# A change to a kernel

A Trainium2 kernel in Tile. Each change is traced through the code before it is run; then its result is given, and at the end why.

## The inputs

From the reference program:

~~~python
D_MODEL = 1024
BATCH = 1
SEQ = 512
DEPTH = 1
HEAD_DIM = 64
N_DIFF_HEADS = (D_MODEL // 2) // (2 * HEAD_DIM)
N_DIL_HEADS = (D_MODEL // 2) // HEAD_DIM
DIFF_WIDTH = N_DIFF_HEADS * 2 * HEAD_DIM
DIL_WIDTH = N_DIL_HEADS * HEAD_DIM
MIX_WIDTH = DIFF_WIDTH + DIL_WIDTH
D_FF = 256 * ((8 * D_MODEL // 3 + 255) // 256)
DILATED_CONFIGS = ((128, 1), (512, 4), (2048, 16))
NUM_BUCKETS = 32
MAX_DISTANCE = 2048
N_BIAS_COLS = 2 * N_DIFF_HEADS + N_DIL_HEADS
Q_BLOCK = 128
EPS = 1e-6
kernel_name = 'hybrid_diffattn_dilated_macaron'
_drawn_inputs = setup_inputs
def setup_inputs(seed: int = 0) -> dict:
    key = jax.random.key(seed)
    ks = jax.random.split(key, 20)
    f32 = jnp.float32
    nrm = lambda k, shape, scale: jax.random.normal(k, shape, f32) * scale
    gain = lambda k, shape: 1.0 + 0.05 * jax.random.normal(k, shape, f32)
    return {
        'x': jax.random.normal(ks[0], (BATCH, SEQ, D_MODEL), f32),
        'ffn1_norm': gain(ks[1], (DEPTH, D_MODEL)),
        'ffn1_w_gate': nrm(ks[2], (DEPTH, D_MODEL, D_FF), D_MODEL ** -0.5),
        'ffn1_w_up': nrm(ks[3], (DEPTH, D_MODEL, D_FF), D_MODEL ** -0.5),
        'ffn1_w_down': nrm(ks[4], (DEPTH, D_FF, D_MODEL), D_FF ** -0.5),
        'mix_norm': gain(ks[5], (DEPTH, D_MODEL)),
        'w_in': nrm(ks[6], (DEPTH, D_MODEL, 3 * MIX_WIDTH), D_MODEL ** -0.5),
        'lambda_q1': nrm(ks[7], (DEPTH, HEAD_DIM), 0.1),
        'lambda_k1': nrm(ks[8], (DEPTH, HEAD_DIM), 0.1),
        'lambda_q2': nrm(ks[9], (DEPTH, HEAD_DIM), 0.1),
        'lambda_k2': nrm(ks[10], (DEPTH, HEAD_DIM), 0.1),
        'subln_gain': gain(ks[11], (DEPTH, 2 * HEAD_DIM)),
        'w_out': nrm(ks[12], (DEPTH, MIX_WIDTH, D_MODEL), MIX_WIDTH ** -0.5),
        'ffn2_norm': gain(ks[13], (DEPTH, D_MODEL)),
        'ffn2_w_gate': nrm(ks[14], (DEPTH, D_MODEL, D_FF), D_MODEL ** -0.5),
        'ffn2_w_up': nrm(ks[15], (DEPTH, D_MODEL, D_FF), D_MODEL ** -0.5),
        'ffn2_w_down': nrm(ks[16], (DEPTH, D_FF, D_MODEL), D_FF ** -0.5),
        'rel_bias': nrm(ks[17], (NUM_BUCKETS, N_BIAS_COLS), 0.3),
        'final_norm': gain(ks[18], (D_MODEL,)),
    }
def setup_inputs(seed=0):
    import zlib
    import numpy as np
    out = dict(_drawn_inputs(seed))
    spreads = {}
    factors = {'lambda_k1': 25.056,
     'lambda_q2': 27.944,
     'lambda_k2': 42.028,
     'ffn2_norm': 3.125,
     'lambda_q1': 8.0,
     'mix_norm': 3.91}
    for name, (base, spread) in spreads.items():
        noise = np.random.default_rng([zlib.crc32(name.encode()), seed]).standard_normal(out[name].shape)
        drawn = base * np.exp(spread * noise) if base else spread * noise
        out[name] = __import__('jax').numpy.asarray(drawn.astype(out[name].dtype))
    for name, factor in factors.items():
        out[name] = (out[name] * factor).astype(out[name].dtype)
    return out
~~~

## The kernel

This version passes the check below.

~~~python
import math
from contextlib import ExitStack
import numpy as np
import concourse.bacc as _bacc
import concourse.bass as bass
import concourse.tile as _tile
from concourse import mybir
from concourse._compat import with_exitstack
from concourse.bass_utils import run_bass_kernel_spmd as _run
from concourse.masks import make_identity
F32 = mybir.dt.float32
F32R = mybir.dt.float32r
I32 = mybir.dt.int32
AF = mybir.ActivationFunctionType
ALU = mybir.AluOpType
AX = mybir.AxisListType
P = 128
S = 512
D = 1024
FF = 2816
KD = D // P
JF = FF // P
HD = 64
NQ = S // P
EPS = 1e-6
LAM0 = 0.8 - 0.6 * math.exp(-0.3 * 0)
NB = 32
MAXD = 2048
RL = 640
BIG = 1.0e30
LAM_MAX = 1.0e30
F32_MAX = 3.4028234e38
PSUM = bass.MemoryType.PSUM
DRAM = bass.MemoryType.DRAM
OFF = [0, 128, 384, 768]
@with_exitstack
def tile_macaron(ctx: ExitStack, tc, xT, wgu1, wd1, wqk, wv, wo, wgu2, wd2,
                 smalls, lams, relb, onehot, addc, out):
    nc = tc.nc
    V, A, G, T = nc.vector, nc.scalar, nc.gpsimd, nc.tensor
    cp = ctx.enter_context(tc.tile_pool(name="cp", bufs=1))
    sl = ctx.enter_context(tc.tile_pool(name="sl", bufs=1))
    wp = ctx.enter_context(tc.tile_pool(name="wp", bufs=3))
    tp = ctx.enter_context(tc.tile_pool(name="tp", bufs=2))
    sp = ctx.enter_context(tc.tile_pool(name="sp", bufs=4))
    pp = ctx.enter_context(tc.tile_pool(name="pp", bufs=4, space=PSUM))
    dp = ctx.enter_context(tc.tile_pool(name="dp", bufs=1, space=DRAM))
    def slot(i, nm, dt=F32):
        return sl.tile([P, S], dt, tag=f"slot{i}", name=nm)
    def mm_bank(nm):
        return pp.tile([P, S], F32, tag="mm", name=nm, bufs=4)
    x = [cp.tile([P, S], F32, tag=f"x{k}", name=f"x{k}") for k in range(KD)]
    xh = [cp.tile([P, S], F32R, tag=f"xh{k}", name=f"xh{k}") for k in range(KD)]
    xl = [cp.tile([P, S], F32R, tag=f"xl{k}", name=f"xl{k}") for k in range(KD)]
    sq = cp.tile([P, S], F32, tag="sq", name="sq")
    sm = cp.tile([P, 4 * KD + 1], F32, tag="sm", name="sm")
    def load_w(src, nm, n=1024):
        raw = wp.tile([P, 1024], F32, tag="raw", name=f"raw_{nm}")
        nc.sync.dma_start(raw[:, :n], src)
        h = wp.tile([P, 1024], F32R, tag="wh", name=f"wh_{nm}")
        l = wp.tile([P, 1024], F32R, tag="wl", name=f"wl_{nm}")
        return raw, h, l
    def split_w(raw, h, l, a, b):
        A.copy(h[:, a:b], raw[:, a:b])
        V.tensor_tensor(l[:, a:b], raw[:, a:b], h[:, a:b].bitcast(F32), op=ALU.subtract)
    def get_w(src, nm, n=1024):
        raw, h, l = load_w(src, nm, n)
        split_w(raw, h, l, 0, n)
        return h, l
    def mm3(po, wh, wl, mh, ml, first, last):
        T.matmul(po, wh, mh, start=first, stop=False)
        T.matmul(po, wh, ml, start=False, stop=False)
        T.matmul(po, wl, mh, start=False, stop=last)
    def split_x(k, norm):
        g = sm[:, norm * KD + k:norm * KD + k + 1]
        A.activation(xh[k][:], x[k][:], AF.Copy, scale=g)
        V.scalar_tensor_tensor(xl[k][:], x[k][:], g, xh[k][:].bitcast(F32),
                               op0=ALU.mult, op1=ALU.subtract)
    def square_x(k):
        if k == 0:
            A.activation(sq[:], x[k][:], AF.Square)
        else:
            t = tp.tile([P, S], F32, tag="ob", name=f"sqt{k}")
            A.activation(t[:], x[k][:], AF.Square)
            G.tensor_tensor(sq[:], sq[:], t[:], op=ALU.add)
    def rsqrt_small(v, n, nm):
        yi = sp.tile([P, n], I32, tag=f"yi{n}", name=f"yi_{nm}")
        V.tensor_single_scalar(yi[:], v.bitcast(I32), 1, op=ALU.logical_shift_right)
        V.tensor_scalar(yi[:], yi[:], -1.0, float(0x5F3759DF), op0=ALU.mult, op1=ALU.add)
        y = yi[:].bitcast(F32)
        t = sp.tile([P, n], F32, tag=f"yt{n}", name=f"yt_{nm}")
        for _ in range(3):
            V.scalar_tensor_tensor(t[:], y, -0.5, y, op0=ALU.mult, op1=ALU.mult)
            V.tensor_tensor(t[:], t[:], v, op=ALU.mult)
            V.scalar_tensor_tensor(y, t[:], 1.5, y, op0=ALU.add, op1=ALU.mult)
        return y
    def rstd(nm):
        ps = pp.tile([P, S], F32, tag="s", name=f"st_{nm}", bufs=2)
        for i in range(NQ):
            T.matmul(ps[:, i:i + 1], sq[:, i * P:(i + 1) * P], ones_d[:, 0:1],
                     start=True, stop=True)
        v = sp.tile([P, NQ], F32, tag="nv", name=f"nv_{nm}")
        V.tensor_scalar_add(v[:], ps[:, :NQ], EPS)
        y = rsqrt_small(v[:], NQ, nm)
        col = sp.tile([P, NQ], F32, tag="rcol", name=f"rcol_{nm}")
        V.tensor_copy(col[:], y)
        dg_ = tp.tile([P, S], F32, tag="ptb", name=f"dg_{nm}")
        dg = dg_[:].rearrange("p (i q) -> p i q", i=NQ)
        for i in range(NQ):
            V.tensor_scalar_mul(dg[:, i, :], ident[:], col[:, i:i + 1])
        pb = pp.tile([P, S], F32, tag="s", name=f"bc_{nm}", bufs=2)
        T.matmul(pb[:], ones_m[:], dg_[:], start=True, stop=True)
        bc = cp.tile([P, S], F32, tag="rbc", name=f"rbc_{nm}")
        V.tensor_copy(bc[:], pb[:])
        return bc, col
    def ffn(wgu, wd, bc_fn, nm, first=None):
        ah, al = [], []
        bc = None
        for j in range(JF):
            pg = mm_bank(f"pg{nm}{j}")
            pu = mm_bank(f"pu{nm}{j}")
            for hf in range(2):
                if j == 0 and first is not None:
                    wh, wl = first(hf)
                else:
                    wh, wl = get_w(wgu[j, hf], f"gu{nm}{j}_{hf}")
                for kk in range(4):
                    k = hf * 4 + kk
                    for c, pt in ((0, pg), (1, pu)):
                        o = kk * 256 + c * P
                        mm3(pt[:], wh[:, o:o + P], wl[:, o:o + P], xh[k][:], xl[k][:],
                            k == 0, k == KD - 1)
            if bc is None:
                bc, _ = bc_fn()
            t1 = tp.tile([P, S], F32, tag="ptb", name=f"t1{nm}{j}")
            V.tensor_tensor(t1[:], pg[:], bc[:], op=ALU.mult)
            A.activation(t1[:], t1[:], AF.Silu)
            t2 = tp.tile([P, S], F32, tag="ob", name=f"t2{nm}{j}")
            V.tensor_tensor(t2[:], pu[:], bc[:], op=ALU.mult)
            V.tensor_tensor(t2[:], t2[:], t1[:], op=ALU.mult)
            h = slot(j, f"ah{nm}{j}", F32R)
            l = slot(JF + j, f"al{nm}{j}", F32R)
            A.copy(h[:], t2[:])
            V.tensor_tensor(l[:], t2[:], h[:].bitcast(F32), op=ALU.subtract)
            ah.append(h)
            al.append(l)
        for m in range(KD):
            po = mm_bank(f"pd{nm}{m}")
            for c0 in range(0, JF, 8):
                n = min(8, JF - c0)
                wh, wl = get_w(wd[m, :, c0 * P:(c0 + n) * P], f"d{nm}{m}_{c0}", n * P)
                for kk in range(n):
                    k = c0 + kk
                    o = kk * P
                    mm3(po[:], wh[:, o:o + P], wl[:, o:o + P], ah[k][:], al[k][:],
                        k == 0, k == JF - 1)
            V.scalar_tensor_tensor(x[m][:], po[:], 0.5, x[m][:], op0=ALU.mult, op1=ALU.add)
            yield m
    nc.scalar.dma_start(sm[:], smalls)
    firsts = []
    for hf in range(2):
        raw = wp.tile([P, 1024], F32, tag="raw", name=f"raw_f{hf}")
        h = wp.tile([P, 1024], F32R, tag="wh", name=f"wh_f{hf}")
        l = wp.tile([P, 1024], F32R, tag="wl", name=f"wl_f{hf}")
        for kk in range(4):
            k = hf * 4 + kk
            nc.sync.dma_start(x[k][:], xT[k * P:(k + 1) * P, :])
            nc.sync.dma_start(raw[:, kk * 256:(kk + 1) * 256], wgu1[0, hf, :, kk * 256:(kk + 1) * 256])
            split_x(k, 0)
            split_w(raw, h, l, kk * 256, (kk + 1) * 256)
        firsts.append((h, l))
    ident = cp.tile([P, P], F32, tag="ident", name="ident")
    make_identity(nc, ident)
    ones_m = cp.tile([P, P], F32, tag="ones", name="ones_m")
    G.memset(ones_m[:], 1.0)
    ones_d = cp.tile([P, 1], F32, tag="onesd", name="ones_d")
    G.memset(ones_d[:], 1.0 / D)
    for k in range(KD):
        square_x(k)
    for m in ffn(wgu1, wd1, lambda: rstd("n1"), "a", first=lambda hf: firsts[hf]):
        split_x(m, 1)
        square_x(m)
    oh = tp.tile([P, 1280], F32, tag="pr0", name="oh")[:NB, :RL]
    nc.scalar.dma_start(oh, onehot)
    rb = sp.tile([NB, 16], F32, tag="rb", name="rb", bufs=1)
    nc.scalar.dma_start(rb[:], relb)
    ac = tp.tile([P, 1280], F32, tag="pr1", name="ac")[:16, :RL]
    nc.scalar.dma_start(ac, addc)
    bv = tp.tile([P, 1280], F32, tag="pr0", name="bv")[:16, :RL]
    for c0 in (0, 320):
        pb = pp.tile([P, S], F32, tag="s", name=f"pbias{c0}", bufs=2)
        T.matmul(pb[:16, :320], rb[:], oh[:, c0:c0 + 320], start=True, stop=True)
        V.tensor_tensor(bv[:, c0:c0 + 320], ac[:, c0:c0 + 320], pb[:16, :320], op=ALU.subtract)
    dt_ = dp.tile([16, P, RL], F32, name="bias_rows")
    nc.scalar.dma_start(dt_[:], bv.rearrange("h (o r) -> h o r", o=1).to_broadcast([16, P, RL]))
    def strip(h, i):
        b = slot(8 + i, f"strip{h}")
        ap = dt_[h, 0:1, :]
        nc.sync.dma_start(b[:], bass.AP(tensor=ap.tensor, offset=ap.offset + P - 1,
                                        ap=[[RL - 1, P], [1, S]]))
        return b
    lt = tp.tile([P, S], F32, tag="ob", name="lt")[:, :4 * HD].rearrange("p (a d) -> p a d", a=4)
    nc.scalar.dma_start(lt.rearrange("p a d -> p (a d)"), lams.to_broadcast([P, 4 * HD]))
    lp = tp.tile([P, S], F32, tag="ob", name="lp")[:, :2 * HD].rearrange("p (a d) -> p a d", a=2)
    V.tensor_tensor(lp, lt[:, 0:2, :], lt[:, 2:4, :], op=ALU.mult)
    ls = sp.tile([P, 2], F32, tag="ls", name="ls", bufs=1)
    V.reduce_sum(ls[:], lp, axis=AX.X)
    A.activation(ls[:], ls[:], AF.Exp)
    nlam = sp.tile([P, 1], F32, tag="nlam", name="nlam", bufs=1)
    V.tensor_tensor(nlam[:], ls[:, 1:2], ls[:, 0:1], op=ALU.subtract)
    V.tensor_scalar_add(nlam[:], nlam[:], -LAM0)
    keep = sp.tile([P, 1], F32, tag="keep", name="keep", bufs=1)
    V.tensor_tensor(keep[:], nlam[:], nlam[:], op=ALU.subtract)
    V.tensor_scalar(nlam[:], nlam[:], LAM_MAX, -LAM_MAX, op0=ALU.min, op1=ALU.max)
    V.tensor_tensor(nlam[:], nlam[:], keep[:], op=ALU.add)
    kap = sp.tile([P, 1], F32, tag="kap", name="kap", bufs=1)
    V.tensor_scalar_mul(kap[:], nlam[:], -1.0)
    V.tensor_tensor(kap[:], kap[:], nlam[:], op=ALU.max)
    V.tensor_scalar_max(kap[:], kap[:], 1.0)
    V.reciprocal(kap[:], kap[:])
    kap_eps = sp.tile([P, 1], F32, tag="kape", name="kap_eps", bufs=1)
    V.tensor_scalar(kap_eps[:], kap[:], EPS, kap[:], op0=ALU.mult, op1=ALU.mult)
    kap_top = sp.tile([P, 1], F32, tag="kapt", name="kap_top", bufs=1)
    V.tensor_scalar(kap_top[:], kap[:], F32_MAX, kap[:], op0=ALU.mult, op1=ALU.mult)
    sub8 = sp.tile([P, 1], F32, tag="sub8", name="sub8", bufs=1)
    V.tensor_scalar_mul(sub8[:], sm[:, 4 * KD:4 * KD + 1], 1.0 - LAM0)
    bc_m = {}
    def mix_stats():
        if not bc_m:
            bc_m["bc"], bc_m["col"] = rstd("n2")
    vt = [[None] * NQ for _ in range(2)]
    def proj_v(vi):
        ps = [mm_bank(f"pv{vi}{i}") for i in range(NQ)]
        for c in range(4):
            wh, wl = get_w(wv[vi, :, c * 1024:(c + 1) * 1024], f"v{vi}{c}")
            for kk in range(2):
                k = 2 * c + kk
                o = kk * S
                for i in range(NQ):
                    xs = slice(i * P, (i + 1) * P)
                    T.matmul(ps[i][:], xh[k][:, xs], wh[:, o:o + S], start=k == 0, stop=False)
                    T.matmul(ps[i][:], xl[k][:, xs], wh[:, o:o + S], start=False, stop=False)
                    T.matmul(ps[i][:], xh[k][:, xs], wl[:, o:o + S], start=False, stop=k == KD - 1)
        for i in range(NQ):
            v = slot(vi * 4 + i, f"v{vi}{i}")
            A.activation(v[:], ps[i][:], AF.Copy, scale=bc_m["col"][:, i:i + 1])
            vt[vi][i] = v
    qk = {}
    def proj_qk(u):
        pq = mm_bank(f"pq{u}")
        pk = mm_bank(f"pk{u}")
        for hf in range(2):
            wh, wl = get_w(wqk[u, hf], f"qk{u}{hf}")
            for kk in range(4):
                k = hf * 4 + kk
                for c, pt in ((0, pq), (1, pk)):
                    o = kk * 256 + c * P
                    mm3(pt[:], wh[:, o:o + P], wl[:, o:o + P], xh[k][:], xl[k][:],
                        k == 0, k == KD - 1)
        mix_stats()
        bc = bc_m["bc"]
        b0 = 28 + (u % 2) * 8
        tq = slot(b0, f"tq{u}")
        V.scalar_tensor_tensor(tq[:], pq[:], -(HD ** -0.5), bc[:], op0=ALU.mult, op1=ALU.mult)
        tk = slot(b0 + 1, f"tk{u}")
        V.tensor_tensor(tk[:], pk[:], bc[:], op=ALU.mult)
        q0 = slot(b0 + 2, f"q0{u}", F32R)
        q1 = slot(b0 + 3, f"q1{u}", F32R)
        k0 = slot(b0 + 4, f"k0{u}", F32R)
        k1 = slot(b0 + 5, f"k1{u}", F32R)
        kl = slot(b0 + 6, f"kl{u}", F32R)
        lo, hi = slice(0, 64), slice(64, 128)
        A.copy(q0[lo, :], tq[lo, :])
        V.tensor_tensor(q0[hi, :], tq[lo, :], q0[lo, :].bitcast(F32), op=ALU.subtract)
        A.copy(k0[lo, :], tk[lo, :])
        A.copy(k0[hi, :], tk[lo, :])
        V.tensor_tensor(kl[lo, :], tk[lo, :], k0[lo, :].bitcast(F32), op=ALU.subtract)
        A.copy(q1[hi, :], tq[hi, :])
        V.tensor_tensor(q1[lo, :], tq[hi, :], q1[hi, :].bitcast(F32), op=ALU.subtract)
        A.copy(k1[hi, :], tk[hi, :])
        A.copy(k1[lo, :], tk[hi, :])
        V.tensor_tensor(kl[hi, :], tk[hi, :], k1[hi, :].bitcast(F32), op=ALU.subtract)
        qk[u] = (q0, q1, k0, k1, kl)
    mh, ml = [], []
    def attention(u):
        q0, q1, k0, k1, kl = qk[u]
        diff = u < 4
        st = [strip(2 * u + m, (u % 2) * 2 + m) for m in range(2)]
        pr = [tp.tile([P, 1280], F32, tag=f"pr{m}", name=f"pr{u}{m}") for m in range(2)]
        mx = sp.tile([P, 2, NQ], F32, tag="mx", name=f"mx{u}")
        lsum = sp.tile([P, 2, NQ], F32, tag="lsum", name=f"ls{u}")
        for m, qs, ks, base in ((0, q0, k0, 0), (1, q1, k1, 64)):
            for i in range(NQ):
                w = (i + 1) * P
                n = max(w, 256)
                ps = pp.tile([P, S], F32, tag="s", name=f"sc{u}{m}{i}", bufs=2)
                qi = slice(i * P, (i + 1) * P)
                T.matmul(ps[:, :n], qs[:, qi], ks[:, :n], start=True, stop=False)
                T.matmul(ps[:, :n], qs[base:base + 64, qi], kl[base:base + 64, :n],
                         start=False, stop=True)
                pi = pr[m][:, OFF[i]:OFF[i] + w]
                V.tensor_tensor_reduce(out=pi, in0=ps[:, :w], in1=st[m][:, S - w:],
                                       op0=ALU.add, op1=ALU.min, scale=1.0, scalar=3.0e38,
                                       accum_out=mx[:, m, i:i + 1])
                A.activation(pi, pi, AF.Exp, scale=-1.0, bias=mx[:, m, i:i + 1],
                             accum_out=lsum[:, m, i:i + 1])
        rl = sp.tile([P, 2, NQ], F32, tag="rl", name=f"rl{u}")
        V.reciprocal(rl[:], lsum[:])
        if diff:
            cc = sp.tile([P, NQ], F32, tag="cc", name=f"cc{u}")
            V.scalar_tensor_tensor(cc[:], lsum[:, 0, :], nlam[:], rl[:, 1, :],
                                   op0=ALU.mult, op1=ALU.mult)
            cs = sp.tile([P, NQ], F32, tag="cs", name=f"cs{u}")
            V.tensor_scalar_mul(cs[:], rl[:, 0, :], kap[:])
            for i in range(NQ):
                ri = slice(OFF[i], OFF[i] + (i + 1) * P)
                V.scalar_tensor_tensor(pr[0][:, ri], pr[1][:, ri], cc[:, i:i + 1], pr[0][:, ri],
                                       op0=ALU.mult, op1=ALU.add)
        po = mm_bank(f"po{u}")
        po3 = po[:].rearrange("p (i d) -> p i d", i=NQ)
        vi = 0 if diff else 1
        fo = (u % 4) * P
        for m in range(1 if diff else 2):
            for i in range(NQ):
                w = (i + 1) * P
                pt = pp.tile([P, S], F32, tag="t", name=f"pt{u}{m}{i}", bufs=2)
                for k in range(i + 1):
                    T.transpose(pt[:, k * P:(k + 1) * P],
                                pr[m][:, OFF[i] + k * P:OFF[i] + (k + 1) * P], ident[:])
                ptb = tp.tile([P, S], F32, tag="ptb", name=f"ptb{u}{m}{i}", bufs=2)
                A.copy(ptb[:, :w], pt[:, :w])
                d0, dn = (0, P) if diff else (m * HD, HD)
                for k in range(i + 1):
                    T.matmul(po3[:, i, d0:d0 + dn], ptb[:, k * P:(k + 1) * P],
                             vt[vi][k][:, fo + d0:fo + d0 + dn], start=k == 0, stop=k == i)
        ob_ = tp.tile([P, S], F32, tag="ob", name=f"ob{u}")
        ob = ob_[:].rearrange("p (i d) -> p i d", i=NQ)
        if diff:
            ss = sp.tile([P, NQ], F32, tag="ss", name=f"ss{u}")
            for i in range(NQ):
                A.activation(ob[:, i, :], po3[:, i, :], AF.Square, scale=cs[:, i:i + 1],
                             accum_out=ss[:, i:i + 1])
            f = sp.tile([P, NQ, 1], F32, tag="f", name=f"f{u}")
            f2 = f[:].rearrange("p i o -> p (i o)")
            V.scalar_tensor_tensor(f2, ss[:], kap_top[:], cs[:], op0=ALU.is_le, op1=ALU.mult)
            V.tensor_scalar(ss[:], ss[:], 1.0 / P, kap_eps[:], op0=ALU.mult, op1=ALU.add)
            y = rsqrt_small(ss[:], NQ, f"a{u}")
            V.tensor_tensor(f2, f2, y, op=ALU.mult)
            V.tensor_tensor(ob, po3, f[:].to_broadcast([P, NQ, P]), op=ALU.mult)
        else:
            for m in range(2):
                V.tensor_tensor(ob[:, :, m * HD:(m + 1) * HD], po3[:, :, m * HD:(m + 1) * HD],
                                rl[:, m, :].rearrange("p (i o) -> p i o", o=1).to_broadcast([P, NQ, HD]),
                                op=ALU.mult)
        ot = pp.tile([P, S], F32, tag="t", name=f"ot{u}", bufs=2)
        for i in range(NQ):
            T.transpose(ot[:, i * P:(i + 1) * P], ob[:, i, :], ident[:])
        h = slot(12 + 2 * u, f"mh{u}", F32R)
        l = slot(13 + 2 * u, f"ml{u}", F32R)
        if diff:
            A.activation(h[:], ot[:], AF.Copy, scale=sub8[:])
            V.scalar_tensor_tensor(l[:], ot[:], sub8[:], h[:].bitcast(F32),
                                   op0=ALU.mult, op1=ALU.subtract)
        else:
            A.copy(h[:], ot[:])
            V.tensor_tensor(l[:], ot[:], h[:].bitcast(F32), op=ALU.subtract)
        mh.append(h)
        ml.append(l)
    proj_qk(0)
    proj_v(0)
    proj_qk(1)
    attention(0)
    proj_qk(2)
    attention(1)
    proj_v(1)
    proj_qk(3)
    attention(2)
    proj_qk(4)
    attention(3)
    proj_qk(5)
    attention(4)
    proj_qk(6)
    attention(5)
    proj_qk(7)
    attention(6)
    attention(7)
    for m in range(KD):
        po = mm_bank(f"pwo{m}")
        wh, wl = get_w(wo[m], f"wo{m}")
        for k in range(KD):
            o = k * P
            mm3(po[:], wh[:, o:o + P], wl[:, o:o + P], mh[k][:], ml[k][:], k == 0, k == KD - 1)
        V.tensor_tensor(x[m][:], po[:], x[m][:], op=ALU.add)
        split_x(m, 2)
        square_x(m)
    for m in ffn(wgu2, wd2, lambda: rstd("n3"), "b"):
        square_x(m)
    bc, _ = rstd("n4")
    for m in range(KD):
        y = tp.tile([P, S], F32, tag="ob", name=f"y{m}")
        V.scalar_tensor_tensor(y[:], x[m][:], sm[:, 3 * KD + m:3 * KD + m + 1], bc[:],
                               op0=ALU.mult, op1=ALU.mult)
        nc.sync.dma_start(out[m * P:(m + 1) * P, :], y[:])
_INS = ["xT", "wgu1", "wd1", "wqk", "wv", "wo", "wgu2", "wd2", "smalls", "lams", "relb",
        "onehot", "addc"]
_OUT_SHAPE = [D, S]
def _bucket(n):
    n = np.maximum(n, 0)
    ex = NB // 2
    nf = np.maximum(n, 1).astype(np.float32)
    large = ex + (np.log(nf / np.float32(ex)) / np.float32(math.log(MAXD / ex))
                  * np.float32(NB - ex)).astype(np.int32)
    large = np.minimum(large, NB - 1)
    return np.where(n < ex, n, large)
def _shape_constants():
    d = S - 1 - np.arange(RL)
    b = _bucket(d)
    ok = d >= 0
    onehot = ((np.arange(NB)[:, None] == b[None, :]) & ok[None, :]).astype(np.float32)
    mult = ((d <= 128) * 1 + (d % 4 == 0) * 1 + (d % 16 == 0) * 1) * ok
    addc = np.zeros((16, RL), np.float32)
    addc[:8] = np.where(ok, 0.0, BIG)
    addc[8:] = np.where(mult > 0, -np.log(np.maximum(mult, 1)), BIG)
    return onehot, addc
def kernel(x, ffn1_norm, ffn1_w_gate, ffn1_w_up, ffn1_w_down, mix_norm, w_in,
           lambda_q1, lambda_k1, lambda_q2, lambda_k2, subln_gain, w_out,
           ffn2_norm, ffn2_w_gate, ffn2_w_up, ffn2_w_down, rel_bias, final_norm):
    a = np.asarray
    def pair_tiles(l, r):
        n = l.shape[1] // P
        t = np.stack([a(l).reshape(2, 4, P, n, P), a(r).reshape(2, 4, P, n, P)], axis=0)
        return np.ascontiguousarray(t.transpose(4, 1, 3, 2, 0, 5)).reshape(n, 2, P, 1024)
    def col_tiles(w):
        k = w.shape[0] // P
        n = w.shape[1] // P
        return np.ascontiguousarray(a(w).reshape(k, P, n, P).transpose(2, 1, 0, 3)).reshape(n, P, k * P)
    wi = a(w_in[0])
    qa, ka, va, qb, kb, vb = [wi[:, i * 512:(i + 1) * 512] for i in range(6)]
    wqk = pair_tiles(np.concatenate([qa, qb], 1), np.concatenate([ka, kb], 1))
    wv = np.stack([np.ascontiguousarray(v.reshape(KD, P, S).transpose(1, 0, 2)).reshape(P, KD * S)
                   for v in (va, vb)])
    gcol = lambda g: a(g).reshape(KD, P).T
    smalls = np.concatenate([gcol(ffn1_norm), gcol(mix_norm), gcol(ffn2_norm), gcol(final_norm),
                             a(subln_gain).reshape(P, 1)], axis=1)
    lams = np.concatenate([a(lambda_q1), a(lambda_q2), a(lambda_k1), a(lambda_k2)], axis=1)
    onehot, addc = _shape_constants()
    arrays = {
        "xT": np.ascontiguousarray(a(x[0]).T),
        "wgu1": pair_tiles(a(ffn1_w_gate[0]), a(ffn1_w_up[0])),
        "wd1": col_tiles(a(ffn1_w_down[0])),
        "wqk": wqk,
        "wv": wv,
        "wo": col_tiles(a(w_out[0])),
        "wgu2": pair_tiles(a(ffn2_w_gate[0]), a(ffn2_w_up[0])),
        "wd2": col_tiles(a(ffn2_w_down[0])),
        "smalls": np.ascontiguousarray(smalls),
        "lams": np.ascontiguousarray(lams),
        "relb": a(rel_bias),
        "onehot": onehot,
        "addc": addc,
    }
    nc = _bacc.Bacc("TRN2", target_bir_lowering=False, num_devices=1)
    args = [nc.dram_tensor(n + "_dram", arrays[n].shape, mybir.dt.from_np(arrays[n].dtype),
                           kind="ExternalInput").ap() for n in _INS]
    args.append(nc.dram_tensor("out_0_dram", _OUT_SHAPE, F32, kind="ExternalOutput").ap())
    with _tile.TileContext(nc) as tc:
        tile_macaron(tc, *args)
    r = _run(nc, [{n + "_dram": arrays[n] for n in _INS}], core_ids=[0])
    return np.ascontiguousarray(r.results[0]["out_0_dram"].T).reshape(1, S, D)
~~~

## The check

Each version is built for the chip and then run in the instruction-level simulator with its race detector on. The run must end, and the outputs must be finite and agree with the reference within bounds. A version can fail by a data race, a semaphore race, a deadlock, NaN or inf, wrong values, a read of memory that it has not written, or a refusal by the build. The simulator fills memory that was never written with NaN and refuses most reads of bytes that still belong to an earlier tile. Tile gives a tile its slot at its first write; tiles of one tag take their slots in the order in which the code first writes them, while other ready work may be reordered; a deadlock over slots is found when the kernel is built. The race detector takes semaphore waits and drains, with what follows from them, as order. Queue order serves between TensorE's matmuls and transposes, except in the row-tile case below; on another engine it does not order a compute instruction's write after an earlier compute instruction's read, whatever the distance. It also counts as data races, when nothing orders them, two engines on one PSUM bank and 32-partition quadrant, reads included; two matmuls from different row tiles of one tiling mode into one bank and quadrant; and two Pool instructions in which different Q7 cores both read or both write the same 16 partitions, the cores being counted from each operand's start partition. A wait on an engine's compute instruction covers its earlier compute instructions. Most reads of SBUF or PSUM bytes last written under another tensor's name are refused, padding included.

## Change 1, to the kernel above

~~~diff
--- before.py
+++ after.py
@@ -113,7 +113,7 @@
         bc = cp.tile([P, S], F32, tag="rbc", name=f"rbc_{nm}")
         V.tensor_copy(bc[:], pb[:])
         return bc, col
-    def ffn(wgu, wd, bc_fn, nm, first=None):
+    def ffn(wgu, wd, bc_fn, nm, first=None, at={}):
         ah, al = [], []
         bc = None
         for j in range(JF):
@@ -132,6 +132,8 @@
                             k == 0, k == KD - 1)
             if bc is None:
                 bc, _ = bc_fn()
+            if j in at:
+                at[j]()
             t1 = tp.tile([P, S], F32, tag="ptb", name=f"t1{nm}{j}")
             V.tensor_tensor(t1[:], pg[:], bc[:], op=ALU.mult)
             A.activation(t1[:], t1[:], AF.Silu)
@@ -177,33 +179,36 @@
     G.memset(ones_d[:], 1.0 / D)
     for k in range(KD):
         square_x(k)
-    for m in ffn(wgu1, wd1, lambda: rstd("n1"), "a", first=lambda hf: firsts[hf]):
-        split_x(m, 1)
-        square_x(m)
-    oh = tp.tile([P, 1280], F32, tag="pr0", name="oh")[:NB, :RL]
-    nc.scalar.dma_start(oh, onehot)
-    rb = sp.tile([NB, 16], F32, tag="rb", name="rb", bufs=1)
-    nc.scalar.dma_start(rb[:], relb)
-    ac = tp.tile([P, 1280], F32, tag="pr1", name="ac")[:16, :RL]
-    nc.scalar.dma_start(ac, addc)
-    bv = tp.tile([P, 1280], F32, tag="pr0", name="bv")[:16, :RL]
-    for c0 in (0, 320):
-        pb = pp.tile([P, S], F32, tag="s", name=f"pbias{c0}", bufs=2)
-        T.matmul(pb[:16, :320], rb[:], oh[:, c0:c0 + 320], start=True, stop=True)
-        V.tensor_tensor(bv[:, c0:c0 + 320], ac[:, c0:c0 + 320], pb[:16, :320], op=ALU.subtract)
     dt_ = dp.tile([16, P, RL], F32, name="bias_rows")
-    nc.scalar.dma_start(dt_[:], bv.rearrange("h (o r) -> h o r", o=1).to_broadcast([16, P, RL]))
+    def bias_rows():
+        oh = tp.tile([P, 1280], F32, tag="pr0", name="oh")[:NB, :RL]
+        nc.scalar.dma_start(oh, onehot)
+        rb = sp.tile([NB, 16], F32, tag="rb", name="rb", bufs=1)
+        nc.scalar.dma_start(rb[:], relb)
+        ac = tp.tile([P, 1280], F32, tag="pr1", name="ac")[:16, :RL]
+        nc.scalar.dma_start(ac, addc)
+        bv = tp.tile([P, 1280], F32, tag="pr0", name="bv")[:16, :RL]
+        for c0 in (0, 320):
+            pb = pp.tile([P, S], F32, tag="s", name=f"pbias{c0}", bufs=2)
+            T.matmul(pb[:16, :320], rb[:], oh[:, c0:c0 + 320], start=True, stop=True)
+            V.tensor_tensor(bv[:, c0:c0 + 320], ac[:, c0:c0 + 320], pb[:16, :320],
+                            op=ALU.subtract)
+        nc.scalar.dma_start(dt_[:], bv.rearrange("h (o r) -> h o r", o=1).to_broadcast([16, P, RL]))
     def strip(h, i):
         b = slot(8 + i, f"strip{h}")
         ap = dt_[h, 0:1, :]
         nc.sync.dma_start(b[:], bass.AP(tensor=ap.tensor, offset=ap.offset + P - 1,
                                         ap=[[RL - 1, P], [1, S]]))
         return b
+    for m in ffn(wgu1, wd1, lambda: rstd("n1"), "a", first=lambda hf: firsts[hf],
+                 at={2: bias_rows}):
+        split_x(m, 1)
+        square_x(m)
     lt = tp.tile([P, S], F32, tag="ob", name="lt")[:, :4 * HD].rearrange("p (a d) -> p a d", a=4)
     nc.scalar.dma_start(lt.rearrange("p a d -> p (a d)"), lams.to_broadcast([P, 4 * HD]))
     lp = tp.tile([P, S], F32, tag="ob", name="lp")[:, :2 * HD].rearrange("p (a d) -> p a d", a=2)
     V.tensor_tensor(lp, lt[:, 0:2, :], lt[:, 2:4, :], op=ALU.mult)
-    ls = sp.tile([P, 2], F32, tag="ls", name="ls", bufs=1)
+    ls = sp.tile([P, 2], F32, tag="lme", name="ls", bufs=1)
     V.reduce_sum(ls[:], lp, axis=AX.X)
     A.activation(ls[:], ls[:], AF.Exp)
     nlam = sp.tile([P, 1], F32, tag="nlam", name="nlam", bufs=1)
@@ -224,175 +229,248 @@
     V.tensor_scalar(kap_top[:], kap[:], F32_MAX, kap[:], op0=ALU.mult, op1=ALU.mult)
     sub8 = sp.tile([P, 1], F32, tag="sub8", name="sub8", bufs=1)
     V.tensor_scalar_mul(sub8[:], sm[:, 4 * KD:4 * KD + 1], 1.0 - LAM0)
-    bc_m = {}
-    def mix_stats():
-        if not bc_m:
-            bc_m["bc"], bc_m["col"] = rstd("n2")
-    vt = [[None] * NQ for _ in range(2)]
-    def proj_v(vi):
-        ps = [mm_bank(f"pv{vi}{i}") for i in range(NQ)]
-        for c in range(4):
-            wh, wl = get_w(wv[vi, :, c * 1024:(c + 1) * 1024], f"v{vi}{c}")
-            for kk in range(2):
-                k = 2 * c + kk
-                o = kk * S
+    units, chunks = [], []
+    held = {}
+    def unit(src, nm):
+        units.append((src, nm))
+        return len(units) - 1
+    loaded, ready = {}, {}
+    def load(n):
+        if n < len(units) and n not in loaded:
+            loaded[n] = load_w(*units[n])
+    def prep(n):
+        if n < len(units) and n not in ready:
+            load(n)
+            raw, h, l = loaded[n]
+            split_w(raw, h, l, 0, 1024)
+            ready[n] = (h, l)
+    def ahead(n):
+        prep(n + 2)
+        load(n + 3)
+        return ready[n]
+    vt = {}
+    def v_chunks(qr):
+        vi, hf = qr // 2, qr % 2
+        us = [unit(wv[qr, c], f"v{qr}{c}") for c in range(2)]
+        st = {}
+        def chunk(k):
+            if k == 0:
+                st["ps"] = [mm_bank(f"pv{qr}{i}") for i in range(2)]
+            wh, wl = ahead(us[k // 4]) if k % 4 == 0 else ready[us[k // 4]]
+            o = (k % 4) * 256
+            for i in range(NQ):
+                po = st["ps"][i // 2][:, (i % 2) * 256:(i % 2) * 256 + 256]
+                xs = slice(i * P, (i + 1) * P)
+                first = k == 0 and i % 2 == 0
+                T.matmul(po, xh[k][:, xs], wh[:, o:o + 256], start=first, stop=False)
+                T.matmul(po, xl[k][:, xs], wh[:, o:o + 256], start=False, stop=False)
+                T.matmul(po, xh[k][:, xs], wl[:, o:o + 256], start=False, stop=k == KD - 1)
+            if k == KD - 1:
                 for i in range(NQ):
-                    xs = slice(i * P, (i + 1) * P)
-                    T.matmul(ps[i][:], xh[k][:, xs], wh[:, o:o + S], start=k == 0, stop=False)
-                    T.matmul(ps[i][:], xl[k][:, xs], wh[:, o:o + S], start=False, stop=False)
-                    T.matmul(ps[i][:], xh[k][:, xs], wl[:, o:o + S], start=False, stop=k == KD - 1)
+                    if hf == 0:
+                        vt[vi, i] = slot(vi * 4 + i, f"v{vi}{i}")
+                    A.activation(vt[vi, i][:, hf * 256:hf * 256 + 256],
+                                 st["ps"][i // 2][:, (i % 2) * 256:(i % 2) * 256 + 256],
+                                 AF.Copy, scale=held["col"][:, i:i + 1])
+        return [lambda k=k: chunk(k) for k in range(KD)]
+    qk = {}
+    lo, hi = slice(0, 64), slice(64, 128)
+    def qk_chunks(u):
+        us = [unit(wqk[u, hf], f"qk{u}{hf}") for hf in range(2)]
+        st = {}
+        def chunk(k):
+            if k == 0:
+                st["pq"] = mm_bank(f"pq{u}")
+                st["pk"] = mm_bank(f"pk{u}")
+            wh, wl = ahead(us[k // 4]) if k % 4 == 0 else ready[us[k // 4]]
+            for c, pt in ((0, st["pq"]), (1, st["pk"])):
+                o = (k % 4) * 256 + c * P
+                mm3(pt[:], wh[:, o:o + P], wl[:, o:o + P], xh[k][:], xl[k][:],
+                    k == 0, k == KD - 1)
+            if k == KD - 1:
+                finish()
+        def finish():
+            bc = held["bc"]
+            b0 = 28 + (u % 2) * 8
+            tq = slot(b0, f"tq{u}")
+            V.scalar_tensor_tensor(tq[:], st["pq"][:], -(HD ** -0.5), bc[:],
+                                   op0=ALU.mult, op1=ALU.mult)
+            tk = slot(b0 + 1, f"tk{u}")
+            V.tensor_tensor(tk[:], st["pk"][:], bc[:], op=ALU.mult)
+            q0 = slot(b0 + 2, f"q0{u}", F32R)
+            q1 = slot(b0 + 3, f"q1{u}", F32R)
+            k0 = slot(b0 + 4, f"k0{u}", F32R)
+            k1 = slot(b0 + 5, f"k1{u}", F32R)
+            kl = slot(b0 + 6, f"kl{u}", F32R)
+            A.copy(q0[lo, :], tq[lo, :])
+            A.copy(k0[lo, :], tk[lo, :])
+            V.tensor_tensor(q0[hi, :], tq[lo, :], q0[lo, :].bitcast(F32), op=ALU.subtract)
+            A.copy(k0[hi, :], tk[lo, :])
+            V.tensor_tensor(kl[lo, :], tk[lo, :], k0[lo, :].bitcast(F32), op=ALU.subtract)
+            A.copy(q1[hi, :], tq[hi, :])
+            A.copy(k1[hi, :], tk[hi, :])
+            V.tensor_tensor(q1[lo, :], tq[hi, :], q1[hi, :].bitcast(F32), op=ALU.subtract)
+            A.copy(k1[lo, :], tk[hi, :])
+            V.tensor_tensor(kl[hi, :], tk[hi, :], k1[hi, :].bitcast(F32), op=ALU.subtract)
+            qk[u] = (q0, q1, k0, k1, kl)
+        return [lambda k=k: chunk(k) for k in range(KD)]
+    mh, ml = [None] * KD, [None] * KD
+    def attention(u, s, at):
+        diff = u < 4
+        st = {}
+        def begin():
+            st["b"] = [strip(2 * u + m, (u % 2) * 2 + m) for m in range(2)]
+            st["pr"] = [tp.tile([P, 1280], F32, tag=f"pr{m}", name=f"pr{u}{m}") for m in range(2)]
+            for n in ("mx", "ls", "rl"):
+                st[n] = sp.tile([P, 2, NQ], F32, tag=n, name=f"{n}{u}")
+            for n in ("cc", "cs", "ss"):
+                st[n] = sp.tile([P, NQ], F32, tag=n, name=f"{n}{u}")
+        def score(m, i):
+            q0, q1, k0, k1, kl = qk[u]
+            qs, ks, base = ((q0, k0, 0), (q1, k1, 64))[m]
+            w = (i + 1) * P
+            n = max(w, 256)
+            ps = pp.tile([P, S], F32, tag="s", name=f"sc{u}{m}{i}", bufs=2)
+            qi = slice(i * P, (i + 1) * P)
+            T.matmul(ps[:, :n], qs[:, qi], ks[:, :n], start=True, stop=False)
+            T.matmul(ps[:, :n], qs[base:base + 64, qi], kl[base:base + 64, :n],
+                     start=False, stop=True)
+            pi = st["pr"][m][:, OFF[i]:OFF[i] + w]
+            V.tensor_tensor_reduce(out=pi, in0=ps[:, :w], in1=st["b"][m][:, S - w:],
+                                   op0=ALU.add, op1=ALU.min, scale=1.0, scalar=3.0e38,
+                                   accum_out=st["mx"][:, m, i:i + 1])
+            A.activation(pi, pi, AF.Exp, scale=-1.0, bias=st["mx"][:, m, i:i + 1],
+                         accum_out=st["ls"][:, m, i:i + 1])
+        def combine(i):
+            V.reciprocal(st["rl"][:, :, i:i + 1], st["ls"][:, :, i:i + 1])
+            if diff:
+                c = st["cc"][:, i:i + 1]
+                V.scalar_tensor_tensor(c, st["ls"][:, 0, i:i + 1], nlam[:],
+                                       st["rl"][:, 1, i:i + 1], op0=ALU.mult, op1=ALU.mult)
+                ri = slice(OFF[i], OFF[i] + (i + 1) * P)
+                p0, p1 = st["pr"]
+                V.scalar_tensor_tensor(p0[:, ri], p1[:, ri], c, p0[:, ri],
+                                       op0=ALU.mult, op1=ALU.add)
+        def turn(m, i):
+            w = (i + 1) * P
+            pt = pp.tile([P, S], F32, tag="t", name=f"pt{u}{m}{i}", bufs=2)
+            for k in range(i + 1):
+                T.transpose(pt[:, k * P:(k + 1) * P],
+                            st["pr"][m][:, OFF[i] + k * P:OFF[i] + (k + 1) * P], ident[:])
+            ptb = tp.tile([P, S], F32, tag="ptb", name=f"ptb{u}{m}{i}", bufs=2)
+            A.copy(ptb[:, :w], pt[:, :w])
+            st["ptb", m, i] = ptb
+        def values(m, i):
+            if "po" not in st:
+                st["po"] = mm_bank(f"po{u}")
+                st["po3"] = st["po"][:].rearrange("p (i d) -> p i d", i=NQ)
+            d0, dn = (0, P) if diff else (m * HD, HD)
+            fo = (u % 4) * P
+            for k in range(i + 1):
+                T.matmul(st["po3"][:, i, d0:d0 + dn], st["ptb", m, i][:, k * P:(k + 1) * P],
+                         vt[u // 4, k][:, fo + d0:fo + d0 + dn], start=k == 0, stop=k == i)
+        def norm():
+            ob_ = tp.tile([P, S], F32, tag="ob", name=f"ob{u}")
+            ob = st["ob"] = ob_[:].rearrange("p (i d) -> p i d", i=NQ)
+            po3, rl = st["po3"], st["rl"]
+            if diff:
+                cs, ss = st["cs"], st["ss"]
+                V.tensor_scalar_mul(cs[:], rl[:, 0, :], kap[:])
+                for i in range(NQ):
+                    A.activation(ob[:, i, :], po3[:, i, :], AF.Square, scale=cs[:, i:i + 1],
+                                 accum_out=ss[:, i:i + 1])
+                f = sp.tile([P, NQ, 1], F32, tag="f", name=f"f{u}")
+                f2 = f[:].rearrange("p i o -> p (i o)")
+                V.scalar_tensor_tensor(f2, ss[:], kap_top[:], cs[:], op0=ALU.is_le, op1=ALU.mult)
+                V.tensor_scalar(ss[:], ss[:], 1.0 / P, kap_eps[:], op0=ALU.mult, op1=ALU.add)
+                y = rsqrt_small(ss[:], NQ, f"a{u}")
+                V.tensor_tensor(f2, f2, y, op=ALU.mult)
+                V.tensor_tensor(ob, po3, f[:].to_broadcast([P, NQ, P]), op=ALU.mult)
+            else:
+                for m in range(2):
+                    r = rl[:, m, :].rearrange("p (i o) -> p i o", o=1).to_broadcast([P, NQ, HD])
+                    V.tensor_tensor(ob[:, :, m * HD:(m + 1) * HD],
+                                    po3[:, :, m * HD:(m + 1) * HD], r, op=ALU.mult)
+        def finish():
+            ot = pp.tile([P, S], F32, tag="t", name=f"ot{u}", bufs=2)
+            for i in range(NQ):
+                T.transpose(ot[:, i * P:(i + 1) * P], st["ob"][:, i, :], ident[:])
+            h = mh[u] = slot(12 + 2 * u, f"mh{u}", F32R)
+            l = ml[u] = slot(13 + 2 * u, f"ml{u}", F32R)
+            if diff:
+                A.activation(h[:], ot[:], AF.Copy, scale=sub8[:])
+                V.scalar_tensor_tensor(l[:], ot[:], sub8[:], h[:].bitcast(F32),
+                                       op0=ALU.mult, op1=ALU.subtract)
+            else:
+                A.copy(h[:], ot[:])
+                V.tensor_tensor(l[:], ot[:], h[:].bitcast(F32), op=ALU.subtract)
+        def put(t, f, *a):
+            at.setdefault(t, []).append((f, a))
+        put(s - 3, begin)
+        tv = max(s + (4 if diff else 3), v_end[u])
         for i in range(NQ):
-            v = slot(vi * 4 + i, f"v{vi}{i}")
-            A.activation(v[:], ps[i][:], AF.Copy, scale=bc_m["col"][:, i:i + 1])
-            vt[vi][i] = v
-    qk = {}
-    def proj_qk(u):
-        pq = mm_bank(f"pq{u}")
-        pk = mm_bank(f"pk{u}")
-        for hf in range(2):
-            wh, wl = get_w(wqk[u, hf], f"qk{u}{hf}")
-            for kk in range(4):
-                k = hf * 4 + kk
-                for c, pt in ((0, pq), (1, pk)):
-                    o = kk * 256 + c * P
-                    mm3(pt[:], wh[:, o:o + P], wl[:, o:o + P], xh[k][:], xl[k][:],
-                        k == 0, k == KD - 1)
-        mix_stats()
-        bc = bc_m["bc"]
-        b0 = 28 + (u % 2) * 8
-        tq = slot(b0, f"tq{u}")
-        V.scalar_tensor_tensor(tq[:], pq[:], -(HD ** -0.5), bc[:], op0=ALU.mult, op1=ALU.mult)
-        tk = slot(b0 + 1, f"tk{u}")
-        V.tensor_tensor(tk[:], pk[:], bc[:], op=ALU.mult)
-        q0 = slot(b0 + 2, f"q0{u}", F32R)
-        q1 = slot(b0 + 3, f"q1{u}", F32R)
-        k0 = slot(b0 + 4, f"k0{u}", F32R)
-        k1 = slot(b0 + 5, f"k1{u}", F32R)
-        kl = slot(b0 + 6, f"kl{u}", F32R)
-        lo, hi = slice(0, 64), slice(64, 128)
-        A.copy(q0[lo, :], tq[lo, :])
-        V.tensor_tensor(q0[hi, :], tq[lo, :], q0[lo, :].bitcast(F32), op=ALU.subtract)
-        A.copy(k0[lo, :], tk[lo, :])
-        A.copy(k0[hi, :], tk[lo, :])
-        V.tensor_tensor(kl[lo, :], tk[lo, :], k0[lo, :].bitcast(F32), op=ALU.subtract)
-        A.copy(q1[hi, :], tq[hi, :])
-        V.tensor_tensor(q1[lo, :], tq[hi, :], q1[hi, :].bitcast(F32), op=ALU.subtract)
-        A.copy(k1[hi, :], tk[hi, :])
-        A.copy(k1[lo, :], tk[hi, :])
-        V.tensor_tensor(kl[hi, :], tk[hi, :], k1[hi, :].bitcast(F32), op=ALU.subtract)
-        qk[u] = (q0, q1, k0, k1, kl)
-    mh, ml = [], []
-    def attention(u):
-        q0, q1, k0, k1, kl = qk[u]
-        diff = u < 4
-        st = [strip(2 * u + m, (u % 2) * 2 + m) for m in range(2)]
-        pr = [tp.tile([P, 1280], F32, tag=f"pr{m}", name=f"pr{u}{m}") for m in range(2)]
-        mx = sp.tile([P, 2, NQ], F32, tag="mx", name=f"mx{u}")
-        lsum = sp.tile([P, 2, NQ], F32, tag="lsum", name=f"ls{u}")
-        for m, qs, ks, base in ((0, q0, k0, 0), (1, q1, k1, 64)):
-            for i in range(NQ):
-                w = (i + 1) * P
-                n = max(w, 256)
-                ps = pp.tile([P, S], F32, tag="s", name=f"sc{u}{m}{i}", bufs=2)
-                qi = slice(i * P, (i + 1) * P)
-                T.matmul(ps[:, :n], qs[:, qi], ks[:, :n], start=True, stop=False)
-                T.matmul(ps[:, :n], qs[base:base + 64, qi], kl[base:base + 64, :n],
-                         start=False, stop=True)
-                pi = pr[m][:, OFF[i]:OFF[i] + w]
-                V.tensor_tensor_reduce(out=pi, in0=ps[:, :w], in1=st[m][:, S - w:],
-                                       op0=ALU.add, op1=ALU.min, scale=1.0, scalar=3.0e38,
-                                       accum_out=mx[:, m, i:i + 1])
-                A.activation(pi, pi, AF.Exp, scale=-1.0, bias=mx[:, m, i:i + 1],
-                             accum_out=lsum[:, m, i:i + 1])
-        rl = sp.tile([P, 2, NQ], F32, tag="rl", name=f"rl{u}")
-        V.reciprocal(rl[:], lsum[:])
-        if diff:
-            cc = sp.tile([P, NQ], F32, tag="cc", name=f"cc{u}")
-            V.scalar_tensor_tensor(cc[:], lsum[:, 0, :], nlam[:], rl[:, 1, :],
-                                   op0=ALU.mult, op1=ALU.mult)
-            cs = sp.tile([P, NQ], F32, tag="cs", name=f"cs{u}")
-            V.tensor_scalar_mul(cs[:], rl[:, 0, :], kap[:])
-            for i in range(NQ):
-                ri = slice(OFF[i], OFF[i] + (i + 1) * P)
-                V.scalar_tensor_tensor(pr[0][:, ri], pr[1][:, ri], cc[:, i:i + 1], pr[0][:, ri],
-                                       op0=ALU.mult, op1=ALU.add)
-        po = mm_bank(f"po{u}")
-        po3 = po[:].rearrange("p (i d) -> p i d", i=NQ)
-        vi = 0 if diff else 1
-        fo = (u % 4) * P
-        for m in range(1 if diff else 2):
-            for i in range(NQ):
-                w = (i + 1) * P
-                pt = pp.tile([P, S], F32, tag="t", name=f"pt{u}{m}{i}", bufs=2)
-                for k in range(i + 1):
-                    T.transpose(pt[:, k * P:(k + 1) * P],
-                                pr[m][:, OFF[i] + k * P:OFF[i] + (k + 1) * P], ident[:])
-                ptb = tp.tile([P, S], F32, tag="ptb", name=f"ptb{u}{m}{i}", bufs=2)
-                A.copy(ptb[:, :w], pt[:, :w])
-                d0, dn = (0, P) if diff else (m * HD, HD)
-                for k in range(i + 1):
-                    T.matmul(po3[:, i, d0:d0 + dn], ptb[:, k * P:(k + 1) * P],
-                             vt[vi][k][:, fo + d0:fo + d0 + dn], start=k == 0, stop=k == i)
-        ob_ = tp.tile([P, S], F32, tag="ob", name=f"ob{u}")
-        ob = ob_[:].rearrange("p (i d) -> p i d", i=NQ)
-        if diff:
-            ss = sp.tile([P, NQ], F32, tag="ss", name=f"ss{u}")
-            for i in range(NQ):
-                A.activation(ob[:, i, :], po3[:, i, :], AF.Square, scale=cs[:, i:i + 1],
-                             accum_out=ss[:, i:i + 1])
-            f = sp.tile([P, NQ, 1], F32, tag="f", name=f"f{u}")
-            f2 = f[:].rearrange("p i o -> p (i o)")
-            V.scalar_tensor_tensor(f2, ss[:], kap_top[:], cs[:], op0=ALU.is_le, op1=ALU.mult)
-            V.tensor_scalar(ss[:], ss[:], 1.0 / P, kap_eps[:], op0=ALU.mult, op1=ALU.add)
-            y = rsqrt_small(ss[:], NQ, f"a{u}")
-            V.tensor_tensor(f2, f2, y, op=ALU.mult)
-            V.tensor_tensor(ob, po3, f[:].to_broadcast([P, NQ, P]), op=ALU.mult)
-        else:
             for m in range(2):
-                V.tensor_tensor(ob[:, :, m * HD:(m + 1) * HD], po3[:, :, m * HD:(m + 1) * HD],
-                                rl[:, m, :].rearrange("p (i o) -> p i o", o=1).to_broadcast([P, NQ, HD]),
-                                op=ALU.mult)
-        ot = pp.tile([P, S], F32, tag="t", name=f"ot{u}", bufs=2)
-        for i in range(NQ):
-            T.transpose(ot[:, i * P:(i + 1) * P], ob[:, i, :], ident[:])
-        h = slot(12 + 2 * u, f"mh{u}", F32R)
-        l = slot(13 + 2 * u, f"ml{u}", F32R)
-        if diff:
-            A.activation(h[:], ot[:], AF.Copy, scale=sub8[:])
-            V.scalar_tensor_tensor(l[:], ot[:], sub8[:], h[:].bitcast(F32),
-                                   op0=ALU.mult, op1=ALU.subtract)
-        else:
-            A.copy(h[:], ot[:])
-            V.tensor_tensor(l[:], ot[:], h[:].bitcast(F32), op=ALU.subtract)
-        mh.append(h)
-        ml.append(l)
-    proj_qk(0)
-    proj_v(0)
-    proj_qk(1)
-    attention(0)
-    proj_qk(2)
-    attention(1)
-    proj_v(1)
-    proj_qk(3)
-    attention(2)
-    proj_qk(4)
-    attention(3)
-    proj_qk(5)
-    attention(4)
-    proj_qk(6)
-    attention(5)
-    proj_qk(7)
-    attention(6)
-    attention(7)
-    for m in range(KD):
-        po = mm_bank(f"pwo{m}")
-        wh, wl = get_w(wo[m], f"wo{m}")
-        for k in range(KD):
+                put(s + 2 * i + m, score, m, i)
+            put(s + 2 * i + 2, combine, i)
+            if diff:
+                put(tv + 2 * i, turn, 0, i)
+                put(tv + 2 * i + 2, values, 0, i)
+            else:
+                for m in range(2):
+                    put(tv + 2 * i + m, turn, m, i)
+                    put(tv + 2 * i + m + 1, values, m, i)
+        put(tv + 9, norm)
+        put(tv + 11, finish)
+    at = {}
+    plan = ["q0", "v0", "q1", "v1", "q2", "q3", "q4", "v2", "q5", "q6", "q7", "v3"]
+    v_end = [8 * plan.index(f"v{u // 2}") + 8 for u in range(8)]
+    for w in plan:
+        chunks += (qk_chunks if w[0] == "q" else v_chunks)(int(w[1]))
+        if w[0] == "q":
+            attention(int(w[1]), len(chunks) + 2, at)
+    WO = 3
+    wo_units = [unit(wo[m], f"wo{m}") for m in range(KD)]
+    wo_ps = {}
+    def wo_mm(m, ks):
+        wh, wl = ready[wo_units[m]]
+        for k in ks:
             o = k * P
-            mm3(po[:], wh[:, o:o + P], wl[:, o:o + P], mh[k][:], ml[k][:], k == 0, k == KD - 1)
-        V.tensor_tensor(x[m][:], po[:], x[m][:], op=ALU.add)
+            mm3(wo_ps[m][:], wh[:, o:o + P], wl[:, o:o + P], mh[k][:], ml[k][:],
+                k == 0, k == KD - 1)
+    def wo_chunk(m, c):
+        if c == 0:
+            prep(wo_units[m] + 2 if m + 2 < WO else 0)
+            wo_ps[m] = mm_bank(f"pwo{m}")
+        wo_mm(m, range(2 * c, 2 * c + 2))
+    for m in range(WO):
+        chunks += [lambda m=m, c=c: wo_chunk(m, c) for c in range(3)]
+    def stats():
+        held["bc"], held["col"] = rstd("n2")
+    at.setdefault(4, []).insert(0, (stats, ()))
+    load(0)
+    load(1)
+    load(2)
+    prep(0)
+    prep(1)
+    with tc.manual_schedule(engines={mybir.EngineType.PE, mybir.EngineType.DVE,
+                                     mybir.EngineType.Activation}):
+        for t in range(max(len(chunks), max(at) + 1)):
+            if t < len(chunks):
+                chunks[t]()
+            for f, a in at.get(t, []):
+                f(*a)
+    def wo_end(m):
+        V.tensor_tensor(x[m][:], wo_ps[m][:], x[m][:], op=ALU.add)
         split_x(m, 2)
         square_x(m)
+    for m in range(WO):
+        wo_mm(m, [KD - 2, KD - 1])
+        wo_end(m)
+    for m in range(WO, KD):
+        prep(wo_units[m])
+        wo_ps[m] = mm_bank(f"pwo{m}")
+        wo_mm(m, range(KD))
+        wo_end(m)
     for m in ffn(wgu2, wd2, lambda: rstd("n3"), "b"):
         square_x(m)
     bc, _ = rstd("n4")
@@ -437,8 +515,8 @@
     wi = a(w_in[0])
     qa, ka, va, qb, kb, vb = [wi[:, i * 512:(i + 1) * 512] for i in range(6)]
     wqk = pair_tiles(np.concatenate([qa, qb], 1), np.concatenate([ka, kb], 1))
-    wv = np.stack([np.ascontiguousarray(v.reshape(KD, P, S).transpose(1, 0, 2)).reshape(P, KD * S)
-                   for v in (va, vb)])
+    wv = np.ascontiguousarray(np.stack([va, vb]).reshape(2, 2, 4, P, 2, 256)
+                              .transpose(0, 4, 1, 3, 2, 5)).reshape(4, 2, P, 1024)
     gcol = lambda g: a(g).reshape(KD, P).T
     smalls = np.concatenate([gcol(ffn1_norm), gcol(mix_norm), gcol(ffn2_norm), gcol(final_norm),
                              a(subln_gain).reshape(P, 1)], axis=1)
~~~

### Trace

1. Hunks in order.
 - `ffn` gains `at={}` and calls `at[j]()` after the statistics.
 - The bias-row block becomes `bias_rows()`, called at `j == 2` of the first FFN. It touches tags `pr0`, `pr1`, `rb`, PSUM tag `s` and DRAM `dt_`.
 - Tag `ls` of the lambda sum becomes `lme`; `ls` now names the softmax sums.
 - The projections become chunks of one k each, with weights fetched ahead (`load`, `prep`, `ahead`; tags `raw`, `wh`, `wl`, 3 buffers).
 - V is done in quarters, two 256-column groups per bank.
 - Attention is cut into `begin`, `score`, `combine`, `turn`, `values`, `norm` and `finish`, placed at times in `at`.
 - Three output-projection tiles (`WO = 3`) start inside the schedule.
 - All of it runs under `tc.manual_schedule` for PE, DVE and Activation.
 - On the host, `wv` becomes [4, 2, P, 1024].

2. Bias rows. `oh` and `bv` take the two `pr0` buffers and `ac` one of `pr1`. `dt_` is created before `ffn` is called, and the DMA that writes it is issued at j=2, before any `strip`. `strip` reads `dt_` through the same hand-built AP as before. The operands stay legal: the subtraction takes one PSUM input, `pb`, and one SBUF input. Closed.

3. Host layout of `wv`. D splits as (2, 4, P) and the columns as (2, 256). After the transpose, `wv[qr, c]` is [P, 4·256] with k = 4c+kk. The code reads `o = (k % 4) * 256` from unit `us[k // 4]`, so they agree. Quarter qr holds vi = qr//2 and columns 256·(qr%2) onward. Unit u needs `fo = (u % 4) * P`, which lies in quarter u//2. `v_end` uses `v{u // 2}`. Closed.

4. Do two V groups in one bank clear each other? `first = k == 0 and i % 2 == 0`: at k=0, i=0 the matmul clears the bank's written-bits and writes columns 0-255. The i=1 matmul has no start, finds clear bits on columns 256-511 and overwrites. The Trainium skill's PSUM page allows exactly this, one `first_mm` per bank with disjoint columns. Bank 2 repeats it with i=2, 3. Closed by that line, as far as clearing goes.

5. Times. The plan gives chunk ranges q0 0-7, v0 8-15, q1 16-23, v1 24-31, q2 32-39, q3 40-47, q4 48-55, v2 56-63, q5 64-71, q6 72-79, q7 80-87, v3 88-95. The `wo` chunks follow: m=0 at 96-98, m=1 at 99-101, m=2 at 102-104. With `s = len(chunks) + 2`: s = 10, 26, 42, 50, 58, 74, 82, 90. `v_end` = 16, 16, 32, 32, 64, 64, 96, 96. So tv = 16, 30, 46, 54, 64, 77, 96, 96. Within a step, `chunks[t]()` runs before the `at[t]` items.

6. Weights. At unit n, `ahead` preps n+2 and loads n+3. The `wh` buffers then hold n, n+1 and n+2, and n-1 has had its last matmul. The raw of n+3 reuses that of n, already split. The last `ahead(23)` preps 25 and loads 26. `wo_chunk(0, 0)` preps 26 over unit 23, which finished at t=95. For m=1 and 2 `prep(0)` does nothing. Units 27-31 are prepped after the block. Closed.

7. Single-buffer slots. The q/k tiles of u are written at 7, 23, 39, 47, 55, 71, 79, 87, against last scores of u-2 at 17, 33, 49, 57, 65, 81 for u = 2..7. Strips are fetched at the same times, so they are equally clear. For `pr0`/`pr1`, u first writes no earlier than s and u-2 last reads no later than its last turn: 42 after 22, 50 after 36, 58 after 52, 74 after 60, 82 after 71, 90 after 84. Closed.

8. First-read checks. `held` is filled at t=4 and first read at t=7. `mh[0..5]` are used by the `wo` chunks from 96; u=5 finishes at 88. For a diff unit, combine(i) at s+2i+2 precedes turn at tv+2i ≥ s+4+2i. For the others, score(m, i) at s+2i+m precedes turn at or after s+3+2i+m. `cc`, `cs` and `ss` of u ≥ 4 are created but neither written nor read. Closed.

9. `ptb` has 2 buffers. In diff units values(i) and turn(i+1) share a time; values was put first, so its buffer goes before the turn needs one. From 96 on u6 and u7 interleave: at 97 come u6 values, u6 turn, u7 values, u7 turn. Two tiles are live, never three. Tag `t`: each `pt` is copied out right after its transposes. Closed.

10. Tag `mm` has 4 buffers (`bufs=4` in `mm_bank`). Live sets:
 - t=18: pq1, pk1, po0 make 3.
 - t=24: pv×2 and po0 (until norm at 25) make 3.
 - t=32: pq2, pk2, po1 make 3.
 - t=48: pq4, pk4, po2 make 3; at 56 pv×2 and po3 also make 3.
 - t=72: pq6, pk6, po4 (until 73) make 3; at 80 pq7, pk7, po5 (until 86) make 3.

 Nothing exceeds 4 up to 95.

11. Does the tail fit too?
 - t=96: `wo_ps[0] = mm_bank("pwo0")`, 1 live.
 - t=97: values(0, 0) of u6 and of u7 first write po6 and po7, 3 live.
 - t=99: pwo1, 4 live.
 - t=102: `wo_chunk(2, 0)` first writes pwo2, the fifth.

 What could be free by then? pwo0 and pwo1 are read by `wo_end`, after the block, following `wo_mm(m, [KD - 2, KD - 1])`. po6 and po7 are read by `norm` at tv+9 = 105. Their matmuls still run at 102 (m=1, i=2), 103 and 104: `put(tv + 2 * i + m + 1, values, m, i)` gives 96+6+1+1 = 104 for the last.

12. Can any release come before pwo2's first matmul? po6 frees only after `norm` on DVE, which needs values(1, 3) on TensorE at t=104, and that stands behind pwo2's matmul of t=102 in the code's TensorE order. po7 is the same. pwo0 frees only after its k=6, 7 matmuls, which need `mh[6]` and `mh[7]` from `finish` at 107, behind it as well. Each of the four holders waits on TensorE work that stands after the waiting matmul: a cycle.

13. Could reordering escape it? Under free reordering the later `values` matmuls could pass pwo2. But TensorE, DVE and Activation are all named in `manual_schedule(engines=...)`, which by its name and use keeps them in written order. Its body is not printed, and that is the one reservation. An overlap of only one of u6 and u7 with the three `pwo` tiles would have made 4; here both have tv = 96, because `v_end` is 96 for each.

14. Ranking. The cycle over the `mm` buffers holds on every run in written order and is met when the kernel is built, before any value is computed. No race, unwritten read or illegal operand turned up in the other places. The forecast is a deadlock over the slots of tag `mm` at pwo2.

Verdict before the run: it deadlocks (chance of passing: 6 in 100).

### Result

The version deadlocked.

~~~text
DeadlockException: Deadlock detected!
Tile wh_wo3_4865 (needed by I-4867, InstTensorCopy from kernel.py::64) is waiting for a slot of tag 'wh' of pool 'wp' (bufs=3); all of that tag's slots are held by wh_wo0_4339, wh_wo1_4442, wh_wo2_4527.
Tile raw_wo6_4974 (needed by I-4975, InstDMACopy from kernel.py::59) is waiting for a slot of tag 'raw' of pool 'wp' (bufs=3); all of that tag's slots are held by raw_wo3_4863, raw_wo4_4900, raw_wo5_4937.
Tile pwo2_4735 (needed by I-4736, InstMatmult from kernel.py::71) is waiting for a slot of tag 'mm' of pool 'pp' (bufs=4); all of that tag's slots are held by po6_4632, po7_4638, pwo0_4605, pwo1_4668.
If the tiles on a line above must be live at the same time, raise bufs= for their tag or give some of them another tag.
  line 544, in kernel: with _tile.TileContext(nc) as tc:
~~~

## Why change 1 failed

Another version passed the same check. Against the failing version (the hunks that bear on the fault; 3 others are left out):

~~~diff
--- before.py
+++ after.py
@@ -422,7 +424,7 @@
         put(tv + 9, norm)
         put(tv + 11, finish)
     at = {}
-    plan = ["q0", "v0", "q1", "v1", "q2", "q3", "q4", "v2", "q5", "q6", "q7", "v3"]
+    plan = ["q0", "v0", "q1", "v1", "q2", "q3", "q4", "v2", "q5", "q6", "v3", "q7"]
     v_end = [8 * plan.index(f"v{u // 2}") + 8 for u in range(8)]
     for w in plan:
         chunks += (qk_chunks if w[0] == "q" else v_chunks)(int(w[1]))
~~~

The rule, stated in the message and inherent in the code: a tile's first write waits until one of its tag's slots is free, and `mm_bank` gives tag `mm` four. In the failing plan `v3` comes last, so `v_end` is 96 for units 6 and 7, and `tv = max(s + ..., v_end[u])` is 96 for both. `pwo0` is first written at t=96, `po6` and `po7` at 97, `pwo1` at 99. At 102 `wo_chunk(2, 0)` needs a fifth slot for `pwo2`. `po6` and `po7` are freed by `norm` at 105, after `values` matmuls up to 104; `pwo0` and `pwo1` need `mh[6]` and `mh[7]`, written at 107, and are read by `wo_end` after the block. All of that needs TensorE work written after the waiting matmul. The `wh` and `raw` lines likely follow: `wo0` to `wo2` keep their weights until those last matmuls.

The repair puts `"v3"` before `"q7"`: `v_end` becomes 88, unit 6 gets tv=88 and its `norm` at 97, unit 7 tv=101. At 102 the live tiles are `pwo0`, `pwo1`, `pwo2` and `po7`: four, a cure. In the first kernel's code every `attention` call stands before the first `pwo`.

On a chip. The build stops while the instructions are being ordered, so no program exists and nothing reaches a chip.

The trace in hindsight. Steps 11 and 12 decided it: `pwo2` as the fifth tile, with holders `pwo0`, `pwo1`, `po6`, `po7`, exactly those in the message. Recounted, s = 90 for unit 7, tv = 96 for units 6 and 7, the last `values` at 104, `norm` at 105 and `finish` at 107 all stand. Step 13 rested on a guess about the unprinted body of `manual_schedule`; the deadlock fits written order on TensorE. The trace did not foresee the `wh` and `raw` waits, which likely follow from the same cycle.

To carry over. When units are interleaved in a hand-ordered schedule, count the live tiles of each PSUM tag at every time step, above all in the tail where a late `v_end` gives two units the same start. For each holder, check that its release does not need work written after the waiting instruction on the same engine.
